# A change to a kernel

A Trainium2 kernel in raw Bass. Each change is traced through the code before it is run; then its result is given, and at the end why.

## The inputs

From the reference program:

~~~python
D_MODEL = 1024
BATCH = 1
SEQ = 256
DEPTH = 1
GRID_W = 64
CTX_LEN = 256
CHUNK = 128
RET_HEADS = 4
RET_DK = 128
RET_DV = 128
ML_HEADS = 4
ML_DH = 128
RET_W = RET_HEADS * RET_DK
RET_VW = RET_HEADS * RET_DV
ML_W = ML_HEADS * ML_DH
N_ML_GATES = 4 * ML_HEADS
FFN_HIDDEN = -((-8 * D_MODEL) // (3 * 256)) * 256
ROPE_BASE = 10000.0
EPS = 1e-6
IN_WIDTHS = (RET_W, RET_W, RET_VW, RET_VW, ML_W, ML_W, ML_W, ML_W, N_ML_GATES, D_MODEL, D_MODEL)
IN_COLS = sum(IN_WIDTHS)
DEPTH_2 = 2
NORM_EPS = 1e-6
NEG_INF = -1e30
A_HEADS = 8
A_KV_HEADS = 2
A_HEAD_DIM = 64
WINDOW = 128
A_BLOCK = 128
B_WIDTH = 512
B_GROUPS = 4
B_CHUNK = 128
C_HEADS = 8
C_Q_LORA = 384
C_KV_LORA = 256
C_NOPE = 64
C_ROPE = 32
C_V = 64
C_BLOCK = 128
D_WIDTH = 512
D_CONV = 3
N_EXPERTS = 16
EXPERT_FF = 1024
EC_FACTOR = 2
A_Q_W = A_HEADS * A_HEAD_DIM
A_KV_W = A_KV_HEADS * A_HEAD_DIM
EVEN_CTX_COLS = 2 * A_KV_W
EVEN_IN = EVEN_CTX_COLS + A_Q_W + 2 * B_WIDTH
EVEN_OUT = A_Q_W + B_WIDTH
def setup_inputs(seed=0):
    out = dict(first_inputs(seed))
    for name, value in second_inputs(seed + 1).items():
        if name != "x":
            out[name + "_2"] = value
    return out
def setup_inputs(seed=0):
    import zlib
    import numpy as np
    out = dict(_drawn_inputs(seed))
    spreads = {}
    factors = {'norm1_gain': 4.389,
     'norm2_gain': 7.098,
     'mod_b_2': 3.621,
     'norm2_g_2': 3.657,
     'ev_sink_2': 8.0,
     'ev_sgu_norm_g_2': 5.561,
     'ev_sgu_b_2': 2.891,
     'od_q_norm_g_2': 8.0,
     'od_w_uq_2': 2.916,
     'od_kv_norm_g_2': 8.0}
    for name, (base, spread) in spreads.items():
        noise = np.random.default_rng([zlib.crc32(name.encode()), seed]).standard_normal(out[name].shape)
        drawn = base * np.exp(spread * noise) if base else spread * noise
        out[name] = jnp.asarray(drawn.astype(out[name].dtype))
    for name, factor in factors.items():
        out[name] = (out[name] * factor).astype(out[name].dtype)
    return out
~~~

## The kernel

This version passes the check below. Parts that the changes do not touch are left out, as marked.

~~~python
from contextlib import ExitStack
import concourse.bass as bass
import numpy as np
from concourse import mybir
F32 = mybir.dt.float32
ACT = mybir.ActivationFunctionType
ALU = mybir.AluOpType
AX = mybir.AxisListType.X
P = 128
D = 1024
KD = D // P
N = 256
TC = N // P
HEADS = 4
FFN = 2816
KF = FFN // P
EPS = 1e-6
SLOTS = 6
E = 16
CAP = 32
FF = 1024
AH = 8
BIG = -1e30
DEPTH2 = 2
HD_SCALE = float(P) ** -0.5
C_ID, C_LE, C_GE, C_ONE, C_SWAP, C_SEL, C_IOTA, C_END = 0, 128, 256, 384, 512, 640, 644, 676
R_TS, R_ST, R_T1, R_TR, R_COS, R_SIN, R_SF, R_SB, R_END = 0, 256, 512, 768, 1024, 1280, 1536, 1538, 1540
M_COS, M_SIN, M_SWAP, M_HI, M_LO, M_END = 0, 256, 512, 640, 768, 896
V_BADA, V_BM = 0, 48
V_N1, V_N2, V_FG, V_C, V_CC = 144, 152, 160, 168, 176
V_M1, V_M2, V_FG2, V_C2, V_CC2 = 184, 200, 216, 224, 232
V_EVB, V_KV, V_QN, V_CONV, V_END = 240, 244, 246, 249, 261
V_TILES = -(-V_END // P)
def rope_table(per_head, heads):
    half = per_head // 2
    nf = per_head // 4
    inv = (10000.0 ** (-np.arange(nf, dtype=np.float32) / np.float32(nf))).astype(np.float32)
    rows = (np.arange(N) // 64).astype(np.float32)
    cols = (np.arange(N) % 64).astype(np.float32)
    ang = np.concatenate([rows[:, None] * inv, cols[:, None] * inv], axis=1).astype(np.float32)
    cos, sin = np.cos(ang).T.astype(np.float32), np.sin(ang).T.astype(np.float32)
    assert cos.shape[0] == half
    return (np.tile(np.concatenate([cos, cos]), (heads, 1)),
            np.tile(np.concatenate([-sin, sin]), (heads, 1)))
def swap_matrix(size, per_head, start=0):
    m = np.zeros((P, P), np.float32)
    half = per_head // 2
    for i in range(start, size):
        o = (i - start) % per_head
        m[i + half if o < half else i - half, i] = 1.0
    return m
# ... lines 52 to 84 left out
    def __init__(self, banks, filled, drained):
        self.banks, self.filled, self.drained = banks, filled, drained
        self.number = {}
    def new(self, job):
        assert job not in self.number, job
        self.number[job] = len(self.number)
        return self.at(job)[1]
    def at(self, job):
        n = self.number[job]
        return n % 8, n // 8 + 1
    def bank(self, job):
        return self.banks[:, self.at(job)[0], :]
    def is_free(self, job):
        b, turn = self.at(job)
        return self.drained[b], turn - 1
    def fills(self, job):
        return self.filled[self.at(job)[0]], 1
    def is_filled(self, job):
        b, turn = self.at(job)
        return self.filled[b], turn
    def is_drained(self, job):
        b, turn = self.at(job)
        return self.drained[b], turn
class Lane:
    def __init__(self, jobs, own, flag):
        self.jobs, self.own, self.flag = jobs, own, flag
        self.n, self.raised, self.last = 0, {}, None
    def steps(self):
        self.n += 1
        self.last = (self.own, self.n)
        return self.own, 1
    def raises(self, name):
        self.raised[name] = self.raised.get(name, 0) + 1
        self.last = (self.flag(name), self.raised[name])
        return self.flag(name), 1
    def frees(self, job):
        self.last = self.jobs.is_drained(job)
        return self.last[0], 1
def two_blocks(nc, t, out):
    with ExitStack() as ctx:
        def sb(name, cols):
            return ctx.enter_context(nc.sbuf_tensor(name, [P, cols], F32))
        semaphores = {}
        def flag(name):
            if name not in semaphores:
                semaphores[name] = ctx.enter_context(nc.semaphore(name))
            return semaphores[name]
        ring = ctx.enter_context(nc.sbuf_tensor("ring", [P, SLOTS, 4096], F32))
        arena = sb("arena", 16384)
        xT = ctx.enter_context(nc.sbuf_tensor("xT", [P, KD, N], F32))
        cT = ctx.enter_context(nc.sbuf_tensor("cT", [P, KD, N], F32))
        hT = ctx.enter_context(nc.sbuf_tensor("hT", [P, 2, KD, N], F32))
        const = sb("const", C_END)
        phase = sb("phase", R_END)
        vec = sb("vec", V_END)
        mod = ctx.enter_context(nc.sbuf_tensor("mod", [P, 3, 48, 2], F32))
        sil_c = ctx.enter_context(nc.sbuf_tensor("sil_c", [P, KD, 32], F32))
        modrow = sb("modrow", 512)
        small = sb("small", 232)
        banks = ctx.enter_context(nc.psum_tensor("banks", [P, 8, 512], F32))
        def carve(at, *shape):
            n = int(np.prod(shape))
            assert at + n <= 16384, (at, shape)
            v = arena[:, at:at + n]
            if len(shape) == 1:
                return v
            names = "abcd"[:len(shape)]
            return v.rearrange(f"p ({' '.join(names)}) -> p {' '.join(names)}",
                               **dict(zip(names[1:], shape[1:])))
        ident = const[:, C_ID:C_ID + P]
# ... lines 155 to 191 left out
        gcols = ctx.enter_context(nc.sbuf_tensor("gcols", [P, 4, 32 + HEADS], F32))
        wcols = ctx.enter_context(nc.sbuf_tensor("wcols", [P, TC, 32 + HEADS], F32))
# ... lines 194 to 208 left out
        e_o = carve(7168, 4, 512)
# ... lines 210 to 219 left out
        o_o = carve(8192, TC, 512)
        o_p, o_pT = carve(9216, 2, 512), carve(10240, 2, 4, P)
        o_cat = hctx
        tokens_of = carve(8192, 4, D)
        y_of = [carve(8192, 4, D), hT[:].rearrange("p a b c -> p (a b c)").rearrange("p (g n) -> p g n", g=4)]
        GT = [carve(12288, 4, N), carve(13312, 4, N)]
# ... lines 226 to 240 left out
        def rows_of(w, c0, width):
            return w.rearrange("(k p) n -> p k n", p=P)[:, :, c0:c0 + width]
        def block_of(name, *parts):
            blocks.append((name, parts))
        def w8(name, w, c0, width):
            block_of(name, (0, (KD, width), rows_of(w, c0, width)))
# ... lines 247 to 298 left out
        jobs = Jobs(banks, filled, drained)
        arrived = [flag(f"weights_in_slot_{s}") for s in range(SLOTS)]
        XJ = 7
# ... lines 302 to 317 left out
        A_TILES = [(0, c, h) for c in range(TC) for h in range(AH)]
        C_TILES = [(1, c, h) for c in range(TC) for h in range(AH)]
        EVEN_TILES, ODD_TILES = A_TILES + C_TILES, A_TILES
        MODS = ([("a", b) for b in range(12)] + [("b", b) for b in range(12)] + [("c", b) for b in range(12)])
        MODL = {"a": 0, "b": 1, "c": 2}
        @block.tensor
        def _(eng):
            mm = nc.tensor.matmul
            def arrives(name):
                return arrived[index[name] % SLOTS], landed[name]
            def slot(name, width):
                return ring[:, index[name] % SLOTS, 0:4096 // width * width].rearrange("p (k n) -> p k n", n=width)
            def used(name, job):
                last_job[name] = job
            def turn(job, pieces):
                o = jobs.bank(job)
                for at, src in pieces:
                    k = src.shape[0]
                    m = src.shape[1]
                    ins = nc.tensor.transpose(o[0:m, at:at + k], src, ident[0:k, 0:k])
                return ins
# ... lines 339 to 352 left out
            def mod_cols(l, b):
                eng.wait_ge(*jobs.is_drained(f"mod_{l}{b}"))
                job = f"modT_{l}{b}"
                if jobs.new(job) > 1:
                    eng.wait_ge(*jobs.is_free(job))
                o = jobs.bank(job)
                c0 = C_SEL + (0 if l == "a" else 2)
                for c in range(4):
                    ins = mm(o[:, 2 * c:2 * c + 2], modrow[:, P * c:P * c + P], const[:, c0:c0 + 2],
                             start=True, stop=True)
                ins.then_inc(*jobs.fills(job))
            pending = []
            def mods(l, b):
                if pending:
                    mod_cols(*pending.pop())
                mod_rows(l, b)
                pending.append((l, b))
            def mods_end():
                while pending:
                    mod_cols(*pending.pop())
            def sum_squares(tag, s):
                if jobs.new(f"{tag}_ss{s}") > 1:
                    eng.wait_ge(*jobs.is_free(f"{tag}_ss{s}"))
                o = jobs.bank(f"{tag}_ss{s}")
                for k in range(KD):
                    if k % 2 == 0:
                        sum_squares.n += 1
                        eng.wait_ge(flag("squares"), sum_squares.n)
                    ins = mm(o[:, 0:N], ones, hT[:, s, k, :], start=(k == 0), stop=(k == KD - 1))
                ins.then_inc(*jobs.fills(f"{tag}_ss{s}"))
            sum_squares.n = 0
            def project(pieces):
                for dst, terms in pieces:
                    for i, (a, b) in enumerate(terms):
                        ins = mm(dst, a, b, start=(i == 0), stop=(i == len(terms) - 1))
                return ins
            def token_major(o, s, c, w):
                return [(o[:, :], [(hT[:, s, k, P * c:P * c + P], w[:, k, :]) for k in range(KD)])]
# ... lines 391 to 501 left out
            def ret_scores(h):
                job = f"rs{h}"
                if jobs.new(job) > 1:
                    eng.wait_ge(*jobs.is_free(job))
                o = jobs.bank(job)
                project([(o[:, N * s:N * s + N], [(rkT[:, h, P * s:P * s + P], rqT[:, h, :])])
                                 for s in range(TC)]).then_inc(*jobs.fills(job))
# ... lines 509 to 645 left out
            def attention(tag, tiles, scores, values):
                T = len(tiles)
                for i in range(T + 3):
                    if i < T:
                        s, c, h = tiles[i]
                        job = f"{tag}_s{i}"
                        if jobs.new(job) > 1:
                            eng.wait_ge(*jobs.is_free(job))
                        o = jobs.bank(job)
                        a, b = scores(s, c, h)
                        masked = tag == "ea" and s == 0
                        ins = mm(o[:, 0:b.shape[-1]], a, b, start=True, stop=not masked, skip_group_check=True)
                        if masked:
                            at, m = ((P, M_HI), (0, M_LO))[c]
                            ins = mm(o[:, at:at + P], ident, phase[:, m:m + P], start=False, stop=True,
                                     skip_group_check=True)
                        ins.then_inc(*jobs.fills(job))
                    if 2 <= i < T + 2:
                        j = i - 2
                        kc = 4 if tiles[j][0] == 0 else 2
                        eng.wait_ge(*jobs.is_drained(f"{tag}_s{j}"))
                        if jobs.new(f"{tag}_t{j}") > 1:
                            eng.wait_ge(*jobs.is_free(f"{tag}_t{j}"))
                        turn(f"{tag}_t{j}", [(P * q, att_p[:, j % 2, P * q:P * q + P]) for q in range(kc)]).then_inc(*jobs.fills(f"{tag}_t{j}"))
                    if i >= 3:
                        j = i - 3
                        s, c, h = tiles[j]
                        eng.wait_ge(*jobs.is_drained(f"{tag}_t{j}"))
                        job = f"{tag}_o{j}"
                        if jobs.new(job) > 1:
                            eng.wait_ge(*jobs.is_free(job))
                        o = jobs.bank(job)
                        kc = range(4) if s == 0 else range(2)
                        project([(o[:, 0:64], [(att_pT[:, j % 2, q, :], values(s, q, h)) for q in kc])]).then_inc(*jobs.fills(job))
                    if tag == "ea" and i % 3 == 1:
                        mods("c", i // 3)
                mods_end()
# ... lines 683 to 743 left out
            def e_scores(s, c, h):
                r = 64 * (h // 4)
                return (e_q[r:r + 64, h % 4, N * s + P * c:N * s + P * c + P],
                        e_k[r:r + 64, N * s:512])
# ... lines 748 to 780 left out
            def routed(l, streams, hname):
# ... lines 782 to 791 left out
                project([(o[:, E * (2 * s + c):E * (2 * s + c) + E],
                                  [(hT[:, s, k, P * c:P * c + P], rws[l][:, k, :]) for k in range(KD)])
                                 for s in streams for c in range(TC)]).then_inc(*jobs.fills(job))
                for s in streams:
                    for c in range(TC):
                        for a in range(2):
                            if jobs.new(f"th{l}{s}{c}{a}") > 1:
                                eng.wait_ge(*jobs.is_free(f"th{l}{s}{c}{a}"))
                            turn(f"th{l}{s}{c}{a}", [(P * j, hT[:, s, 4 * a + j, P * c:P * c + P]) for j in range(4)]).then_inc(*jobs.fills(f"th{l}{s}{c}{a}"))
                eng.wait_ge(flag("affinities"), l + 1)
                if jobs.new(f"at{l}") > 1:
                    eng.wait_ge(*jobs.is_free(f"at{l}"))
                turn(f"at{l}", [(P * c, affp[:, c, :]) for c in range(TC)]).then_inc(*jobs.fills(f"at{l}"))
                eng.wait_ge(flag("chosen"), l + 1)
                if jobs.new(f"mk{l}") > 1:
# ... lines 807 to 811 left out
                    eng.wait_ge(*jobs.is_free(job))
                o = jobs.bank(job)
                project([(o[:, 0:48], [(tri_le, mt[:, 0, :])]),
                                 (o[:, 48:96], [(ones, mt[:, 0, :]), (tri_le, mt[:, 1, :])])]).then_inc(*jobs.fills(job))
                for s in streams:
                    eng.wait_ge(flag("selection"), sum(len(q) for q in ([0, 1], [0])[:l]) + s + 1)
                    for k in range(KD):
                        job = f"ga{l}{s}{k}"
                        if jobs.new(job) > 1:
                            eng.wait_ge(*jobs.is_free(job))
                        o = jobs.bank(job)
                        project([(o[:, :], [(tokens_of[:, 2 * s + c, P * k:P * k + P], sel_of[2 * s][:, c, :])
                                                    for c in range(TC)])]).then_inc(*jobs.fills(job))
                for s in streams:
                    eng.wait_ge(flag("weighted"), sum(len(q) for q in ([0, 1], [0])[:l]) + s + 1)
                    for g in range(0, 4, 2):
                        if jobs.new(f"GT{l}{s}{g}") > 1:
# ... lines 829 to 831 left out
            def experts(l, G):
                M = P // G
                W = FF // G
# ... lines 835 to 837 left out
                with eng.Fori(0, 4) as g4:
                    for i in range(4):
                        e = g4 * 4 + i
                        def stage_in(which):
                            for half in range(2):
                                j = 2 * which + half
                                eng.wait_ge(arrived[at[j]], g4 * 64 + (16 * i + base[j]))
                                yield half, ring[:, at[j], :].rearrange("p (k n) -> p k n", n=FF)
                        eng.wait_ge(flag("expert_tokens"), g4 * 4 + (E * l + i + 1))
# ... lines 847 to 869 left out
            def combine(l, streams):
                eng.wait_ge(flag("y_by_act"), E * (l + 1))
                eng.wait_ge(flag("y_by_dve"), E * (l + 1))
                for s in streams:
                    for n in range(4):
                        job = f"cb{l}{s}{n}"
                        if jobs.new(job) > 1:
                            eng.wait_ge(*jobs.is_free(job))
                        o = jobs.bank(job)
                        project([(o[:, N * j:N * j + N],
                                          [(y_of[s][:, g, P * (2 * n + j):P * (2 * n + j) + P], GT[s][:, g, :])
                                           for g in range(4)]) for j in range(2)]).then_inc(*jobs.fills(job))
# ... lines 882 to 1025 left out
        def _(eng):
            def load(i):
                name, parts = blocks[i]
                for off, (a, w), src in parts:
                    dst = ring[:, i % SLOTS, 0:a * w].rearrange("p (a w) -> p a w", w=w)
                    eng.dma_start(dst[:, :, off:off + src.shape[2]], src).then_inc(arrived[i % SLOTS], 16)
            def release(i):
                if i >= SLOTS:
                    eng.wait_ge(*jobs.is_filled(last_job[blocks[i - SLOTS][0]]))
# ... lines 1035 to 1068 left out
                def part(e, j):
                    w, half = parts[j]
                    src = t[w][l][bass.ds(e, 1)] if not isinstance(e, int) else t[w][l][e:e + 1]
                    src = src.rearrange("a (k p) n -> p (a k) n", p=P)[:, 4 * half:4 * half + 4, :]
                    s = (first + j) % SLOTS
                    eng.dma_start(ring[:, s, :].rearrange("p (k n) -> p k n", n=FF), src).then_inc(arrived[s], 16)
# ... lines 1075 to 1083 left out
            def after_experts(l, lo, hi, done):
                for i in range(lo, hi):
                    j = i - first_experts[l] - 6 * E
                    if j < SLOTS:
                        eng.wait_ge(flag("experts_pe"), XJ * E * (l + 1) - XJ + done[j])
                    else:
                        release(i)
                    load(i)
            done = experts(0)
            eng.wait_ge(flag("att_out_even"), 1)
            eng.dma_start(phase[:, 0:M_END], t["const_odd"]).then_inc(flag("odd_consts_in"), 16)
            after_experts(0, index["ock"], first_experts[1], done)
            experts(1)
# ... lines 1097 to 1101 left out
        def flat(a):
            names = "abcd"[:len(a.shape) - 1]
            return a.rearrange(f"p {' '.join(names)} -> p ({' '.join(names)})") if len(names) > 1 else a
        def columns(a, n):
            return a.unsqueeze(2).broadcast_to((a.shape[0], a.shape[1], n))
        def over(a, n):
            return a.unsqueeze(1).broadcast_to((a.shape[0], n, a.shape[1]))
        def shift_of(L, which, c, k):
            return mod[:, L, KD * which + k, c:c + 1]
        x_junk = carve(15648, P)
        def x_slots(l):
            return carve(0, E, KD, CAP * (2 - l))
        @block.scalar
        def _(eng):
            act = Lane(jobs, flag("act_done"), flag)
            A = nc.scalar.activation
            def mod_copy(l, b):
                eng.wait_ge(*jobs.is_filled(f"mod_{l}{b}"))
                o = jobs.bank(f"mod_{l}{b}")
                A(modrow[:], o[:, :], ACT.Copy).then_inc(*act.frees(f"mod_{l}{b}"))
            def squares(s, src, residuals=None):
                eng.wait_ge(*act.last)
                for a in range(4):
                    for job in (residuals[a] if residuals else ()):
                        eng.wait_ge(*jobs.is_drained(job))
                    A(hT[:, s, 2 * a:2 * a + 2], src[:, 2 * a:2 * a + 2], ACT.Square).then_inc(*act.raises("squares"))
            def stds(tag, s, width=N, n=D):
                eng.wait_ge(*jobs.is_filled(f"{tag}_ss{s}"))
                o = jobs.bank(f"{tag}_ss{s}")
                eng.wait_ge(*act.last)
                A(o[:, 0:width], o[:, 0:width], ACT.Sqrt, scale=1.0 / n, bias=eps).then_inc(*act.raises("std"))
            def affine(tag, s, L, c, which, hname):
                eng.wait_ge(*jobs.is_drained(f"{tag}_ss{s}"))
                for k in range(KD // 2):
                    ins = A(hT[:, s, k, :], hT[:, s, k, :], ACT.Identity, scale=gainA[:, s, k:k + 1],
                            bias=shift_of(L, which, c, k))
                ins.then_inc(*act.raises(hname))
            eng.wait_ge(flag("small_set"), 1)
            eng.wait_ge(*jobs.is_drained(f"vec{V_TILES - 1}"))
# ... lines 1141 to 1143 left out
            for a in range(4):
                eng.wait_ge(*jobs.is_filled(f"xt0{a}"))
                o = jobs.bank(f"xt0{a}")
                A(xT[:, 2 * a:2 * a + 2, :], o[:, :].rearrange("p (b n) -> p b n", b=2), ACT.Copy).then_inc(*act.frees(f"xt0{a}"))
            for a in range(4):
                eng.wait_ge(*jobs.is_drained(f"xt1{a}"))
# ... lines 1150 to 1156 left out
            affine("n1", 0, 0, 0, 0, "h1_0")
            def log_sigmoid_part(dst, x, flagged):
                eng.wait_ge(*act.last)
                A(dst, x, ACT.Abs).then_inc(*act.steps())
                eng.wait_ge(*act.last)
                A(dst, dst, ACT.Exp, scale=-1.0).then_inc(*act.steps())
                eng.wait_ge(*act.last)
                A(dst, dst, ACT.Ln, bias=ones[0:dst.shape[0], 0:1]).then_inc(*act.raises(flagged))
            eng.wait_ge(flag("decay_in"), 16)
            log_sigmoid_part(segs[:, 0:8], lg, "log1p")
# ... lines 1167 to 1169 left out
            for i, s in enumerate((1, 0)):
# ... lines 1171 to 1176 left out
                else:
                    A(rG[0:64, :], rG[0:64, :], ACT.Exp, scale=-1.0).then_inc(*act.raises("row_exp"))
            for n, dst in (("rk", rkT), ("rv", rv), ("mk", mkT), ("mv", mv)):
                for c in range(TC):
# ... lines 1181 to 1230 left out
            def ml_exps(h):
                if h >= 2:
                    eng.wait_ge(*jobs.is_filled(f"mo{h - 2}1"))
                for d in range(2):
                    job = f"cr{h}{d}"
                    eng.wait_ge(*jobs.is_filled(job))
                    o = jobs.bank(job)
                    eng.wait_ge(flag("ml_w"), 2 * h + d + 1)
                    A(q_ml[:, h % 2, d, :], o[:, 0:N], ACT.Exp, scale=-1.0,
                                bias=mc_rep[:, 32 * d + h:32 * d + h + 1]).then_inc(*act.frees(job))
                    A(p_ml[:, h % 2, d, :], p_ml[:, h % 2, d, :], ACT.Exp, scale=-1.0).then_inc(*act.raises("ml_weighted"))
            def ml_abs(h):
                for c in range(TC):
                    eng.wait_ge(*jobs.is_filled(f"mo{h}{c}"))
                    o = jobs.bank(f"mo{h}{c}")
                    eng.wait_ge(*act.last)
                    A(dn[:, (2 * h + c) % 4, :], o[:, 0:258].rearrange("p (d n) -> p d n", d=2)[:, :, P],
                               ACT.Abs).then_inc(*act.raises("abs_den"))
# ... lines 1249 to 1303 left out
            def attention(tag, tiles, p, pT, scale, with_sink):
                T = len(tiles)
                for i in range(T + 3):
                    if 2 <= i < T + 2:
                        j = i - 2
                        eng.wait_ge(*jobs.is_filled(f"{tag}_t{j}"))
                        o = jobs.bank(f"{tag}_t{j}")
                        kc = 4 if tiles[j][0] == 0 else 2
                        if j >= 2:
                            eng.wait_ge(*jobs.is_filled(f"{tag}_o{j - 2}"))
                        A(pT[:, j % 2, 0:kc, :], o[:, 0:P * kc].rearrange("p (k n) -> p k n", n=P), ACT.Copy).then_inc(*act.frees(f"{tag}_t{j}"))
                    if i < T:
                        s, c, h = tiles[i]
                        w = 512 if s == 0 else N
                        eng.wait_ge(*jobs.is_filled(f"{tag}_s{i}"))
                        o = jobs.bank(f"{tag}_s{i}")
                        if i >= 2:
                            eng.wait_ge(*jobs.is_filled(f"{tag}_t{i - 2}"))
                        eng.wait_ge(flag(f"neg_max_{tag}"), i + 1)
                        if with_sink:
                            A(att[:, i % 8, 3:4], sink[:, h:h + 1], ACT.Exp, bias=att[:, i % 8, 1:2]).then_inc(*act.steps())
                        A(p[:, i % 2, 0:w], o[:, 0:w], ACT.Exp, bias=att[:, i % 8, 1:2], scale=scale,
                                    accum_out=att[:, i % 8, 2:3]).then_inc(*act.frees(f"{tag}_s{i}"))
                    if tag == "ea" and i % 3 == 1:
                        mod_copy("c", i // 3)
# ... lines 1329 to 1332 left out
            o = jobs.bank("e_k")
            A(e_k, o[:, :], ACT.Copy).then_inc(*act.frees("e_k"))
            for j in range(4):
                eng.wait_ge(*jobs.is_filled(f"e_q{j}"))
                o = jobs.bank(f"e_q{j}")
                A(e_q[:, j, :], o[:, :], ACT.Copy).then_inc(*act.frees(f"e_q{j}"))
            for c in range(4):
                eng.wait_ge(*jobs.is_filled(f"eu{c}"))
# ... lines 1341 to 1347 left out
            eng.wait_ge(*act.last)
            A(lnst[:, :, 2], lnst[:, :, 2], ACT.Sqrt, scale=1.0 / 512, bias=eps).then_inc(*act.raises("sgu_std"))
            eng.wait_ge(flag("sink_in"), 16)
            attention("ea", EVEN_TILES, e_p, e_pT, 64.0 ** -0.5, True)
            for c in range(4):
                eng.wait_ge(*jobs.is_filled(f"ect{c}0"))
                o = jobs.bank(f"ect{c}0")
                A(e_cat[:, 0:4, P * c:P * c + P], o[:, :].rearrange("p (j n) -> p j n", n=P), ACT.Copy).then_inc(*act.frees(f"ect{c}0"))
            def routed(l, streams, tag, L, hname, residuals):
                for s in streams:
# ... lines 1358 to 1360 left out
                for s in streams:
                    affine(tag, s, L, s, 3, f"{hname}_{s}")
                eng.wait_ge(flag("logits"), l + 1)
                eng.wait_ge(*act.last)
                A(logit[:, 0:32 * len(streams)], logit[:, 0:32 * len(streams)], ACT.Exp).then_inc(*act.raises("router_exp"))
                for s in streams:
                    for c in range(TC):
                        eng.wait_ge(*jobs.is_filled(f"th{l}{s}{c}1"))
                        o = jobs.bank(f"th{l}{s}{c}1")
                        A(tokens_of[:, 2 * s + c, 512:1024], o[:, :], ACT.Copy).then_inc(*act.frees(f"th{l}{s}{c}1"))
                for s in streams:
                    for k in range(1, KD, 2):
                        eng.wait_ge(*jobs.is_filled(f"ga{l}{s}{k}"))
                        o = jobs.bank(f"ga{l}{s}{k}")
                        A(x_slots(l)[:, :, k, CAP * s:CAP * s + CAP], o[:, :].rearrange("p (e m) -> p e m", e=E), ACT.Copy).then_inc(*act.frees(f"ga{l}{s}{k}"))
            def experts(l, G):
                W = FF // G
                eng.wait_ge(flag("expert_tokens"), E * l + 1)
                with eng.Fori(0, 4) as g4:
                    for i in range(4):
# ... lines 1381 to 1383 left out
                        eng.wait_ge(flag("experts_pe"), n + 5)
                        A(x_gT[:, 0:W], banks[:, 2, 0:W], ACT.Copy).then_inc(flag("expert_gatedT"), 1)
                        eng.wait_ge(flag("experts_pe"), n + 7)
                        for q in range(G // 2):
# ... lines 1388 to 1405 left out
            for j in range(2):
                eng.wait_ge(*jobs.is_filled(f"ock{j}"))
                o = jobs.bank(f"ock{j}")
                A(o_ckv[:, j, :], o[:, :], ACT.Copy).then_inc(*act.frees(f"ock{j}"))
            eng.wait_ge(*jobs.is_filled("okr"))
            o = jobs.bank("okr")
            A(o_kr[64:96, :], o[64:96, :], ACT.Copy).then_inc(*act.frees("okr"))
            eng.wait_ge(*act.last)
            A(o_sq[:], o_ckv[:], ACT.Square).then_inc(*act.raises("sq_kv"))
            for j in range(3):
                eng.wait_ge(*jobs.is_filled(f"ocq{j}"))
                o = jobs.bank(f"ocq{j}")
                A(o_cq[:, j, :], o[:, 0:N], ACT.Copy).then_inc(*act.frees(f"ocq{j}"))
            for n, dst in (("ogb", o_gb), ("ogc", o_gc), ("ohh", o_hh)):
                for a in range(2):
# ... lines 1421 to 1441 left out
            for a in range(4):
                eng.wait_ge(*jobs.is_filled(f"oq{a}"))
                o = jobs.bank(f"oq{a}")
                A(flat(o_q[0:96, 2 * a:2 * a + 2, :]), o[0:96, :], ACT.Copy).then_inc(*act.frees(f"oq{a}"))
            eng.wait_ge(flag("q_normed"), 1)
            eng.wait_ge(*jobs.is_filled("oq3"))
            attention("oa", ODD_TILES, o_p, o_pT, 96.0 ** -0.5, False)
            for c in range(TC):
                eng.wait_ge(*jobs.is_filled(f"oct{c}"))
                o = jobs.bank(f"oct{c}")
                A(o_cat[:, 0:4, P * c:P * c + P], o[:, :].rearrange("p (j n) -> p j n", n=P), ACT.Copy).then_inc(*act.frees(f"oct{c}"))
            routed(1, (0,), "r1", 2, "h6", [[f"oo{a}"] for a in range(4)])
            experts(1, 4)
# ... lines 1455 to 1460 left out
            for c in range(TC):
                eng.wait_ge(*jobs.is_filled(f"out{c}0"))
                o = jobs.bank(f"out{c}0")
                A(stage[0][:, c, 0:512], o[:, :], ACT.Copy).then_inc(*act.frees(f"out{c}0"))
        @block.vector
        def _(eng):
            dve = Lane(jobs, flag("dve_done"), flag)
            V = nc.vector
            TT, TS, STT = V.tensor_tensor, V.tensor_scalar, V.scalar_tensor_tensor
            stds_seen = [0]
            def mod_evac(l, b):
                eng.wait_ge(*jobs.is_filled(f"modT_{l}{b}"))
                o = jobs.bank(f"modT_{l}{b}")
                v = V_BADA + 4 * b if l == "a" else V_BM + 48 * (MODL[l] - 1) + 4 * b
                eng.wait_ge(*dve.last)
                TT(mod[:, MODL[l], 4 * b:4 * b + 4, :], o[:, 0:8].rearrange("p (c s) -> p c s", s=2),
                             columns(vec[:, v:v + 4], 2), ALU.add).then_inc(*dve.frees(f"modT_{l}{b}"))
            def std_ready():
                stds_seen[0] += 1
                eng.wait_ge(flag("std"), stds_seen[0])
            def gains(s, L, c, which, gain):
                eng.wait_ge(*dve.last)
                STT(gainA[:, s, :], mod[:, L, KD * which:KD * which + KD, c], 1.0, vec[:, gain:gain + KD], ALU.add, ALU.mult).then_inc(*dve.steps())
            def normalise(tag, s, src, dst):
                std_ready()
                eng.wait_ge(*jobs.is_filled(f"{tag}_ss{s}"))
                o = jobs.bank(f"{tag}_ss{s}")
                eng.wait_ge(*dve.last)
                V.reciprocal(o[:, 0:N], o[:, 0:N]).then_inc(*dve.steps())
                eng.wait_ge(*dve.last)
                TT(dst, src[:], over(o[:, 0:N], KD), ALU.mult).then_inc(*dve.frees(f"{tag}_ss{s}"))
            def affine(s, L, c, which, hname):
                eng.wait_ge(*dve.last)
                for k in range(KD // 2, KD):
                    ins = TS(hT[:, s, k, :], hT[:, s, k, :], gainA[:, s, k:k + 1], shift_of(L, which, c, k),
                             ALU.mult, ALU.add)
                ins.then_inc(*dve.raises(hname))
            def residual(job, x, n0, L, which, c):
                eng.wait_ge(*jobs.is_filled(job))
                o = jobs.bank(job)
                for j in range(2):
                    ins = STT(x[:, n0 + j, :], o[:, N * j:N * j + N], mod[:, L, KD * which + n0 + j, c:c + 1],
                              x[:, n0 + j, :], ALU.mult, ALU.add)
                ins.then_inc(*dve.frees(job))
            def raise_after(name):
                eng.wait_ge(*dve.last)
                V.tensor_copy(small[:, 225:226], eps).then_inc(*dve.raises(name))
# ... lines 1508 to 1539 left out
            def fwd(a):
                return a[0:32, :]
            def bwd(a):
                return a[32:64, ::-1]
# ... lines 1544 to 1562 left out
            def unflip(dst, src):
                eng.wait_ge(*dve.last)
                V.tensor_copy(dst[0:32, :], fwd(src)).then_inc(*dve.steps())
                eng.wait_ge(*dve.last)
                V.tensor_copy(dst[32:64, :], bwd(src)).then_inc(*dve.steps())
# ... lines 1568 to 1607 left out
            def ctx_keys(m, c):
                job = f"c_{('rk', 'mk')[m]}{c}"
                eng.wait_ge(*jobs.is_filled(job))
                o = jobs.bank(job)
                for d in range(2):
                    w = src_ret[:, d, c, :] if m == 0 else wcols[:, c, 32 * d:32 * d + 4]
                    ins = TT(k_src[m][d][:, c, :].rearrange("p (h n) -> p h n", h=HEADS),
                             o[:, :].rearrange("p (h n) -> p h n", h=HEADS), columns(w, P), ALU.mult)
                ins.then_inc(*dve.frees(job))
# ... lines 1617 to 1747 left out
            for b in range(KD):
                eng.wait_ge(*jobs.is_filled(f"fo{b}"))
                o = jobs.bank(f"fo{b}")
                STT(xT[:, b, :], o[:, 0:N], mod[:, 0, 40 + b, 0:1], xT[:, b, :], ALU.mult, ALU.add).then_inc(*dve.frees(f"fo{b}"))
                if b == 0:
                    mod_evac("b", 11)
                if b == 3:
                    gains(1, 1, 1, 1, V_M1)
                    normalise("e1", 1, cT, hT[:, 1])
                    affine(1, 1, 1, 0, "h3_1_v")
            normalise("nf", 0, xT, xT[:])
            def attention(tag, tiles, scale, with_sink, dst):
                T = len(tiles)
                for i in range(T + 4):
                    if i < T:
                        s, c, h = tiles[i]
                        eng.wait_ge(*jobs.is_filled(f"{tag}_s{i}"))
                        o = jobs.bank(f"{tag}_s{i}")
                        w = 512 if s == 0 else N
                        a = att[:, i % 8, :]
                        eng.wait_ge(*dve.last)
                        V.tensor_reduce(a[:, 0:1], o[:, 0:w], AX, ALU.max).then_inc(*dve.steps())
                        eng.wait_ge(*dve.last)
                        if with_sink:
                            TS(a[:, 1:2], a[:, 0:1], -scale, neg_sink[:, h:h + 1], ALU.mult, ALU.min).then_inc(*dve.raises(f"neg_max_{tag}"))
                        else:
                            TS(a[:, 1:2], a[:, 0:1], -scale, None, ALU.mult).then_inc(*dve.raises(f"neg_max_{tag}"))
                    if i >= 4:
                        j = i - 4
                        s, c, h = tiles[j]
                        a = att[:, j % 8, :]
                        eng.wait_ge(*jobs.is_drained(f"{tag}_s{j}"))
                        if with_sink:
                            eng.wait_ge(*dve.last)
                            TT(a[:, 2:3], a[:, 2:3], a[:, 3:4], ALU.add).then_inc(*dve.steps())
                        eng.wait_ge(*dve.last)
                        V.reciprocal(a[:, 0:1], a[:, 2:3]).then_inc(*dve.steps())
                        eng.wait_ge(*jobs.is_filled(f"{tag}_o{j}"))
                        o = jobs.bank(f"{tag}_o{j}")
                        eng.wait_ge(*dve.last)
                        TS(dst[:, 2 * s + c, 64 * h:64 * h + 64], o[:, 0:64], a[:, 0:1], None, ALU.mult).then_inc(*dve.frees(f"{tag}_o{j}"))
                    if tag == "ea" and i % 3 == 1 and i > 1:
                        mod_evac("c", i // 3 - 1)
                if tag == "ea":
                    mod_evac("c", 11)
# ... lines 1793 to 1803 left out
            def rope_sum(job, x, j, count, name, rows=slice(0, P)):
                eng.wait_ge(*jobs.is_filled(job))
                o = jobs.bank(job)[rows, 0:N * j]
                if j == 2:
                    o2 = o.rearrange("p (j n) -> p j n", j=2)
                    eng.wait_ge(*dve.last)
                    TT(o2, o2, over(sinA[rows, :], 2), ALU.mult).then_inc(*dve.steps())
                else:
                    eng.wait_ge(*dve.last)
                    TT(o, o, sinA[rows, :], ALU.mult).then_inc(*dve.steps())
                    o2 = o
                eng.wait_ge(flag(f"cos_{name}"), count)
                eng.wait_ge(*dve.last)
                TT(x, x, o2, ALU.add).then_inc(*dve.frees(job))
                raise_after(f"rope_{name}")
            rope_sum("esw0", e_k[:, 0:N], 1, 1, "even")
# ... lines 1820 to 1823 left out
            eng.wait_ge(*dve.last)
            TS(lnst[:, :, 1], lnst[:, :, 0], -1.0 / 512, None, ALU.mult).then_inc(*dve.steps())
            for c in range(4):
                eng.wait_ge(*dve.last)
                TS(e_w[:, c, :], e_w[:, c, :], lnst[:, c, 1:2], None, ALU.add).then_inc(*dve.steps())
                eng.wait_ge(*dve.last)
                STT(e_cat[:, 0, :], e_w[:, c, :], 1.0, e_w[:, c, :], ALU.mult, ALU.mult, accum_out=lnst[:, c, 2:3]).then_inc(*dve.steps())
# ... lines 1831 to 1834 left out
            for c in range(4):
                eng.wait_ge(*dve.last)
                STT(e_w[:, c, :], e_w[:, c, :], lnst[:, c, 3:4], e_gain, ALU.mult, ALU.mult).then_inc(*dve.raises("sgu_v"))
            eng.wait_ge(flag("sink_in"), 16)
            eng.wait_ge(*dve.last)
            TS(neg_sink, sink, -1.0, None, ALU.mult).then_inc(*dve.steps())
            attention("ea", EVEN_TILES, 64.0 ** -0.5, True, e_o)
            raise_after("att_out_even")
            for c in range(4):
                eng.wait_ge(*jobs.is_filled(f"em{c}"))
                o = jobs.bank(f"em{c}")
                for g in range(4):
                    u = e_u[:, c, P * g:P * g + P]
# ... lines 1848 to 1860 left out
            def routed(l, streams, tag, L):
# ... lines 1862 to 1870 left out
                grouped = lambda a: a.rearrange("p (g e) -> p g e", e=E)
                mxr = rt4[:, 0, 0:2 * ns]
                eng.wait_ge(*dve.last)
                V.tensor_reduce(mxr, grouped(o[:, 0:m]), AX, ALU.max).then_inc(*dve.steps())
                eng.wait_ge(*dve.last)
                TT(grouped(logit[:, 0:m]), grouped(o[:, 0:m]), columns(mxr, E), ALU.subtract).then_inc(*dve.frees(f"rt{l}"))
                eng.wait_ge(*dve.last)
                V.memset(affp[:], 0.0).then_inc(*dve.steps())
                raise_after("logits")
                eng.wait_ge(flag("router_exp"), l + 1)
                eng.wait_ge(*dve.last)
                V.tensor_reduce(mxr, grouped(logit[:, 0:m]), AX, ALU.add).then_inc(*dve.steps())
                eng.wait_ge(*dve.last)
                V.reciprocal(mxr, mxr).then_inc(*dve.steps())
                affs = aff.rearrange("p s c e -> p (s c) e")
                eng.wait_ge(*dve.last)
                TT(affs[:, 0:2 * ns, :], grouped(logit[:, 0:m]), columns(mxr, E), ALU.mult).then_inc(*dve.steps())
                for s in streams:
                    eng.wait_ge(*dve.last)
                    V.tensor_copy(affp[:, :, 32 * s:32 * s + E], aff[:, s, :, :]).then_inc(*dve.steps())
                raise_after("affinities")
                for s in streams:
                    for c in range(TC):
                        eng.wait_ge(*jobs.is_filled(f"th{l}{s}{c}0"))
                        o = jobs.bank(f"th{l}{s}{c}0")
                        V.tensor_copy(tokens_of[:, 2 * s + c, 0:512], o[:, :]).then_inc(*dve.frees(f"th{l}{s}{c}0"))
                eng.wait_ge(*jobs.is_filled(f"at{l}"))
                o = jobs.bank(f"at{l}")
                eng.wait_ge(*dve.last)
                V.tensor_copy(aw[0:48, :], o[0:48, 0:N]).then_inc(*dve.frees(f"at{l}"))
                for r in range(CAP // 8):
                    eng.wait_ge(*dve.last)
# ... lines 1903 to 1905 left out
                eng.wait_ge(*dve.last)
                TS(mk[0:48, :], aw[0:48, :], -1.0, None, ALU.is_equal).then_inc(*dve.raises("chosen"))
                eng.wait_ge(*jobs.is_filled(f"mk{l}"))
                o = jobs.bank(f"mk{l}")
# ... lines 1910 to 1915 left out
                for s in streams:
                    for c in range(TC):
                        S = sel_of[2 * s][:, c, :].rearrange("p (e m) -> p e m", e=E)
                        eng.wait_ge(*dve.last)
                        TT(S, over(iota, E), columns(pm[:, c, 32 * s:32 * s + E], CAP), ALU.is_equal).then_inc(*dve.steps())
                    raise_after("selection")
                for s in streams:
                    for c in range(TC):
                        S = sel_of[2 * s][:, c, :].rearrange("p (e m) -> p e m", e=E)
                        G = sel_of[2 * s + 1][:, c, :].rearrange("p (e m) -> p e m", e=E)
# ... lines 1926 to 1940 left out
            def experts(l, G):
                W = FF // G
# ... lines 1943 to 1959 left out
            def combine(l, streams, L):
                for s in streams:
                    for n in range(4):
                        residual(f"cb{l}{s}{n}", (xT, cT)[s], 2 * n, L, 5, s)
# ... lines 1964 to 2001 left out
            eng.wait_ge(*dve.last)
            TT(o_kr[64:96, 0:N], o_kr[64:96, 0:N], o[64:96, 0:N], ALU.add).then_inc(*dve.frees("osk"))
            raise_after("kr_roped")
            eng.wait_ge(*dve.last)
            V.tensor_copy(o_k[64:96, 0:4, :], over(o_kr[64:96, :], 4)).then_inc(*dve.steps())
            raise_after("kr_copied")
            for a in range(4):
                rope_sum(f"osq{a}", o_q[0:96, 2 * a:2 * a + 2, :], 2, a + 1, "odd", slice(0, 96))
            attention("oa", ODD_TILES, 96.0 ** -0.5, False, o_o)
            raise_after("att_out_odd")
            for a in range(4):
                residual(f"oo{a}", xT, 2 * a, 2, 2, 0)
            routed(1, (0,), "r1", 2)
            experts(1, 4)
            combine(1, (0,), 2)
# ... lines 2017 to 2022 left out
        def _(eng):
            pool = Lane(jobs, flag("pool_done"), flag)
            G = nc.gpsimd
# ... lines 2026 to 2045 left out
            for i, (n, x) in enumerate((("rk", rkT), ("rq", rqT))):
                if n == "rq":
                    eng.wait_ge(flag("decays"), 1)
                    left, right = decay[:, :, 0:P], decay[:, :, 3 * P:4 * P]
                    eng.wait_ge(*pool.last)
                    G.tensor_tensor(left, left, over(tri_le, HEADS), ALU.mult).then_inc(*pool.steps())
                    eng.wait_ge(*pool.last)
                    G.tensor_tensor(right, right, over(tri_ge, HEADS), ALU.mult).then_inc(*pool.steps())
                    eng.wait_ge(*pool.last)
                    G.tensor_tensor(left, left, right, ALU.add).then_inc(*pool.steps())
                    eng.wait_ge(*pool.last)
                    G.tensor_copy(right, left).then_inc(*pool.raises("decays_whole"))
# ... lines 2058 to 2088 left out
            def chosen_tokens(l):
# ... lines 2090 to 2093 left out
                M = CAP * (2 - l)
# ... lines 2095 to 2134 left out
_INS = ["x", "c", "ctx", "c_ctx", "w_ada", "b_ada", "norm1_gain", "norm2_gain", "w_in", "mlstm_gate_bias",
# ... lines 2136 to 2139 left out
def kernel(**inputs):
# ... lines 2141 to 2146 left out
    for name, a in named.items():
        arrays[f"in_{name}_dram"] = a
        t[name] = nc.dram_tensor(f"in_{name}_dram", a.shape, mybir.dt.from_np(a.dtype), kind="ExternalInput").ap()
    out = nc.dram_tensor("out_0_dram", (1, N, D), F32, kind="ExternalOutput").ap()
# ... lines 2151 to 2154 left out
~~~

## The check

Each version is built for the chip and then run in the instruction-level simulator with its race detector on. The run must end, and the outputs must be finite and agree with the reference within bounds. A version can fail by a data race, a semaphore race, a deadlock, NaN or inf, wrong values, a read of memory that it has not written, or a refusal by the build. The simulator fills memory that was never written with NaN and refuses most reads of bytes that still belong to an earlier tile.

## Change 1, to the kernel above

~~~diff
--- before.py
+++ after.py
@@ -653,13 +653,7 @@
                             eng.wait_ge(*jobs.is_free(job))
                         o = jobs.bank(job)
                         a, b = scores(s, c, h)
-                        masked = tag == "ea" and s == 0
-                        ins = mm(o[:, 0:b.shape[-1]], a, b, start=True, stop=not masked, skip_group_check=True)
-                        if masked:
-                            at, m = ((P, M_HI), (0, M_LO))[c]
-                            ins = mm(o[:, at:at + P], ident, phase[:, m:m + P], start=False, stop=True,
-                                     skip_group_check=True)
-                        ins.then_inc(*jobs.fills(job))
+                        mm(o[:, 0:b.shape[-1]], a, b, start=True, stop=True).then_inc(*jobs.fills(job))
                     if 2 <= i < T + 2:
                         j = i - 2
                         kc = 4 if tiles[j][0] == 0 else 2
@@ -1125,13 +1119,15 @@
                     for job in (residuals[a] if residuals else ()):
                         eng.wait_ge(*jobs.is_drained(job))
                     A(hT[:, s, 2 * a:2 * a + 2], src[:, 2 * a:2 * a + 2], ACT.Square).then_inc(*act.raises("squares"))
+            norm_of = {}
             def stds(tag, s, width=N, n=D):
+                norm_of[tag, s] = len(norm_of) + 1
                 eng.wait_ge(*jobs.is_filled(f"{tag}_ss{s}"))
                 o = jobs.bank(f"{tag}_ss{s}")
                 eng.wait_ge(*act.last)
                 A(o[:, 0:width], o[:, 0:width], ACT.Sqrt, scale=1.0 / n, bias=eps).then_inc(*act.raises("std"))
             def affine(tag, s, L, c, which, hname):
-                eng.wait_ge(*jobs.is_drained(f"{tag}_ss{s}"))
+                eng.wait_ge(flag("first_normed"), norm_of[tag, s])
                 for k in range(KD // 2):
                     ins = A(hT[:, s, k, :], hT[:, s, k, :], ACT.Identity, scale=gainA[:, s, k:k + 1],
                             bias=shift_of(L, which, c, k))
@@ -1365,9 +1361,11 @@
                 A(logit[:, 0:32 * len(streams)], logit[:, 0:32 * len(streams)], ACT.Exp).then_inc(*act.raises("router_exp"))
                 for s in streams:
                     for c in range(TC):
-                        eng.wait_ge(*jobs.is_filled(f"th{l}{s}{c}1"))
-                        o = jobs.bank(f"th{l}{s}{c}1")
-                        A(tokens_of[:, 2 * s + c, 512:1024], o[:, :], ACT.Copy).then_inc(*act.frees(f"th{l}{s}{c}1"))
+                        for a in range(2):
+                            eng.wait_ge(*jobs.is_filled(f"th{l}{s}{c}{a}"))
+                            o = jobs.bank(f"th{l}{s}{c}{a}")
+                            A(tokens_of[:, 2 * s + c, 512 * a:512 * a + 512], o[:, :],
+                              ACT.Copy).then_inc(*act.frees(f"th{l}{s}{c}{a}"))
                 for s in streams:
                     for k in range(1, KD, 2):
                         eng.wait_ge(*jobs.is_filled(f"ga{l}{s}{k}"))
@@ -1488,7 +1486,8 @@
                 eng.wait_ge(*dve.last)
                 V.reciprocal(o[:, 0:N], o[:, 0:N]).then_inc(*dve.steps())
                 eng.wait_ge(*dve.last)
-                TT(dst, src[:], over(o[:, 0:N], KD), ALU.mult).then_inc(*dve.frees(f"{tag}_ss{s}"))
+                TT(dst[:, 0:4], src[:, 0:4], over(o[:, 0:N], 4), ALU.mult).then_inc(*dve.raises("first_normed"))
+                TT(dst[:, 4:8], src[:, 4:8], over(o[:, 0:N], 4), ALU.mult).then_inc(*dve.frees(f"{tag}_ss{s}"))
             def affine(s, L, c, which, hname):
                 eng.wait_ge(*dve.last)
                 for k in range(KD // 2, KD):
@@ -1756,7 +1755,7 @@
                     normalise("e1", 1, cT, hT[:, 1])
                     affine(1, 1, 1, 0, "h3_1_v")
             normalise("nf", 0, xT, xT[:])
-            def attention(tag, tiles, scale, with_sink, dst):
+            def attention(tag, tiles, scale, mask, with_sink, dst):
                 T = len(tiles)
                 for i in range(T + 4):
                     if i < T:
@@ -1765,6 +1764,10 @@
                         o = jobs.bank(f"{tag}_s{i}")
                         w = 512 if s == 0 else N
                         a = att[:, i % 8, :]
+                        if mask and s == 0:
+                            at, m = mask[c]
+                            eng.wait_ge(*dve.last)
+                            TT(o[:, at:at + P], o[:, at:at + P], m, ALU.add).then_inc(*dve.steps())
                         eng.wait_ge(*dve.last)
                         V.tensor_reduce(a[:, 0:1], o[:, 0:w], AX, ALU.max).then_inc(*dve.steps())
                         eng.wait_ge(*dve.last)
@@ -1838,7 +1841,8 @@
             eng.wait_ge(flag("sink_in"), 16)
             eng.wait_ge(*dve.last)
             TS(neg_sink, sink, -1.0, None, ALU.mult).then_inc(*dve.steps())
-            attention("ea", EVEN_TILES, 64.0 ** -0.5, True, e_o)
+            attention("ea", EVEN_TILES, 64.0 ** -0.5,
+                      [(P, phase[:, M_HI:M_HI + P]), (0, phase[:, M_LO:M_LO + P])], True, e_o)
             raise_after("att_out_even")
             for c in range(4):
                 eng.wait_ge(*jobs.is_filled(f"em{c}"))
@@ -1874,9 +1878,9 @@
                 V.tensor_reduce(mxr, grouped(o[:, 0:m]), AX, ALU.max).then_inc(*dve.steps())
                 eng.wait_ge(*dve.last)
                 TT(grouped(logit[:, 0:m]), grouped(o[:, 0:m]), columns(mxr, E), ALU.subtract).then_inc(*dve.frees(f"rt{l}"))
+                raise_after("logits")
                 eng.wait_ge(*dve.last)
                 V.memset(affp[:], 0.0).then_inc(*dve.steps())
-                raise_after("logits")
                 eng.wait_ge(flag("router_exp"), l + 1)
                 eng.wait_ge(*dve.last)
                 V.tensor_reduce(mxr, grouped(logit[:, 0:m]), AX, ALU.add).then_inc(*dve.steps())
@@ -1889,11 +1893,6 @@
                     eng.wait_ge(*dve.last)
                     V.tensor_copy(affp[:, :, 32 * s:32 * s + E], aff[:, s, :, :]).then_inc(*dve.steps())
                 raise_after("affinities")
-                for s in streams:
-                    for c in range(TC):
-                        eng.wait_ge(*jobs.is_filled(f"th{l}{s}{c}0"))
-                        o = jobs.bank(f"th{l}{s}{c}0")
-                        V.tensor_copy(tokens_of[:, 2 * s + c, 0:512], o[:, :]).then_inc(*dve.frees(f"th{l}{s}{c}0"))
                 eng.wait_ge(*jobs.is_filled(f"at{l}"))
                 o = jobs.bank(f"at{l}")
                 eng.wait_ge(*dve.last)
@@ -2007,7 +2006,7 @@
             raise_after("kr_copied")
             for a in range(4):
                 rope_sum(f"osq{a}", o_q[0:96, 2 * a:2 * a + 2, :], 2, a + 1, "odd", slice(0, 96))
-            attention("oa", ODD_TILES, 96.0 ** -0.5, False, o_o)
+            attention("oa", ODD_TILES, 96.0 ** -0.5, None, False, o_o)
             raise_after("att_out_odd")
             for a in range(4):
                 residual(f"oo{a}", xT, 2 * a, 2, 2, 0)
~~~

### Trace

1. The hunks in order.
 - PE `attention`: drops the mask matmul into the score bank; one matmul with start and stop remains.
 - ACT `stds`/`affine`: a new table `norm_of`; the wait moves from `jobs.is_drained(f"{tag}_ss{s}")` to semaphore `first_normed`.
 - ACT `routed`: copies both halves `th{l}{s}{c}0` and `...1` into `tokens_of`.
 - DVE `normalise`: the product is split into blocks 0:4 (raises `first_normed`) and 4:8 (frees the bank).
 - DVE `attention`: a mask add in the PSUM score bank, with the new argument `mask`; two call sites follow.
 - DVE `routed`: `raise_after("logits")` moves ahead of the `affp` memset; the `th...0` copies go.

2. Mask on DVE: is the operand legal and ordered? `TT(o[:, at:at + P], o[:, at:at + P], m, ALU.add)` has one PSUM input, one SBUF input and an fp32 PSUM output. The Trainium skill's PSUM page allows one PSUM tensor input and 4-byte writes. Tile 0 is (0,0,0): at=128, `M_HI`. Tile 8 has c=1: at=0, `M_LO`. Tile 16 has s=1: no add. The columns match the removed PE code. `eng.wait_ge(*jobs.is_filled(f"{tag}_s{i}"))` precedes the add, and `dve.last` orders the reduce after it. ACT's Exp waits for `neg_max_ea` at i+1, raised after the reduce. One engine at a time holds the bank.

3. Who writes `phase[:, M_HI:...]` before the DVE read? The first load is in lines left out; DVE already reads `sinA` in `rope_sum` before this attention, but the extent of that wait is not printed. The overwrite with `const_odd` waits for `att_out_even`, raised by DVE after all its mask reads, so that side closes.

4. `logits` moved: ACT's Exp needs only `logit`, written by the TT before `raise_after`, which itself waits for `dve.last`. `affp` is still zeroed before `affinities`. This one closes.

5. Split `normalise`: does ACT's half overlap the second TT? ACT's affine touches `hT[:, s, k]` for k 0..3, the region of the first TT. The second TT writes 4..7 and reads the bank, which ACT no longer touches. The gain write precedes it through `dve.last` waits. DVE's own affine waits for `dve.last`, now the drained increment of the second TT; it works on 4..7 only. The region ordering is sound if the count is right.

6. Is the count right? `norm_of[tag, s] = len(norm_of) + 1` numbers every `stds` call. `first_normed` rises once per `normalise` call. The question is whether some `stds` has no `normalise`.
 - `def stds(tag, s, width=N, n=D)` carries a width and a divisor. Block norms have width 256 and n 1024, the defaults, so the parameters serve other norms.
 - The odd block has such norms: `A(o_sq[:], o_ckv[:], ACT.Square)` raising `sq_kv`, a q norm flagged `q_normed`, gains at `V_KV` (2 columns) and `V_QN` (3 columns).
 - `normalise` cannot serve them. It fixes the width at `o[:, 0:N]` and now takes blocks 0:4 and 4:8 of its source; `o_ckv` has 2 blocks of 512 columns and `o_cq` has 3 blocks. DVE must use `std_ready()` directly there, which is why it is a separate function.
 The calls themselves are among lines left out, so this rests on the parameters and shapes.

7. Effect by number. Let K be the block norms before the latents. Up to there `stds` and `normalise` pair one for one, so the affine (`n1`, 0) waits for its own turn and the even layer runs. The kv and q calls then take K+1 and K+2 without any `first_normed` increment. In `routed(1, (0,), "r1", ...)` the `stds` entry becomes K+3, while DVE's r1 `normalise` brings `first_normed` to K+1. ACT waits for K+3. The missing increments could come only from later norms, and DVE reaches the final norm after `experts(1, 4)` and `combine(1, (0,), 2)`. These need the tokens and y of the experts, hence `h6` from this very ACT affine. The cycle is closed: ACT waits for DVE, DVE for PE, PE for ACT.

8. Tokens moved to ACT: can the PE wait on a bank that nobody drains? At l=0 the jobs are rt=0, th=1..8, at=9. Job 8 reuses bank 0, drained by DVE's subtract. Job 9 needs job 1 drained, by ACT after `router_exp`, which needs `logits` only. No cycle there.

9. Who orders ACT's `tokens_of` writes before PE's `ga` reads? The removed DVE copies were covered by `selection`, a DVE flag. Now only bank reuse orders them. At l=0, ga k=0 is about job 12 and waits for job 4, so both c for s=0 are in. At l=1 the jobs are rt=0, th=1..4, at=5, mk=6, prefix=7, ga k=0=8. Job 8 waits for job 0 (rt) only, while it reads columns 0:128 written by ACT from th jobs 1 and 3. `selection` comes from DVE, whose last ACT dependency printed is `router_exp`, raised before those copies. Nothing printed orders the pair: a data race on `tokens_of` at l=1 for k=0..2, save for anything in the partly left out `routed`.

10. Ranking. The race of step 9 lies after the r1 affine of step 7 in the second router, so it is not reached if ACT stops there. The miscounted semaphore stops on every schedule, given that the latent norms use `stds`. The forecast is a hang at the second router's affine, with the `tokens_of` race as the next candidate should the latent norms bypass `stds`.

Verdict before the run: it deadlocks (chance of passing: 6 in 100).

### Result

The version failed with a data race.

~~~text
RaceCondition: Single-core race (core 0)
READ(arena) without proper synchronization with prior op WRITE(arena) which is Activation instruction #536, but this READ is only synchronized with Activation instructions through #535.
Prior Instruction I-6257 : ACT Activation wait:S[psum_filled_3]>=61 out=[dt.float32@arena_set+8192:[[16384, 128], [1, 512]]] in=[dt.float32@banks_set+1536:[[4096, 128], [1, 512]], 0, 1, 0] func=ActivationFunctionType.Copy  update:S[psum_drained_3]++1
Current Instruction I-4163 :  PE Matmult wait:S[psum_drained_2]>=61 out=[dt.float32@banks_set+1024:[[4096, 128], [1, 512]]] in=[dt.float32@hT_set:[[4096, 128], [1, 512]], dt.float32@arena_set+8192:[[16384, 128], [1, 128]]] start_tensor_calc=True stop_tensor_calc=False tile_size=(128, 128) tile_position=(0, 0) 
~~~

## Trying a fix

Step 9 found it. The PE read of `arena`+8192 is `ga100`, job 490, waiting `psum_drained_2` at 61 for `rt1`; ACT #536 is the copy of `th1000`, job 483 on bank 3. PE needs a wait on ACT's last token copy before the gathers.

~~~diff
--- before.py
+++ after.py
@@ -810,4 +810,5 @@
                 for s in streams:
                     eng.wait_ge(flag("selection"), sum(len(q) for q in ([0, 1], [0])[:l]) + s + 1)
+                    eng.wait_ge(*jobs.is_drained(f"th{l}{s}{TC - 1}1"))
                     for k in range(KD):
                         job = f"ga{l}{s}{k}"
~~~

ACT drains each stream's token tiles in order, so the last drain covers all four copies that the gathers read. Those copies need only `router_exp` and earlier PE transposes, so no cycle arises. For s=1 at l=0 the bank may already be a turn ahead, but that increment follows the counted one. PE reaching this gather speaks against a stop at r1; a later norm count or value error remains the risk. Chance of passing: 88 in 100.

The patched version passed the check.

The run confirms that one wait per stream on ACT's last `th` copy orders the gathers (the patched version was not run on a chip). It cures the fault. The wait also covers the half `a=1`, which the gathers of k=0 to 3 do not read, so it orders slightly more than those gathers need. Nothing else of the change is undone. The wait at l=0 was not tested alone; bank reuse already ordered those reads.

## Why change 1 failed

The rule comes from the kernel's own semaphores: a reader on another engine must wait, directly or through a chain of waits, on something that is ordered after the write. Before the change, DVE made the `a=0` copies ahead of `raise_after("selection")`, so `selection` covered them. ACT's `a=1` half was covered by bank reuse at l=1: ga k=4 waits for the last th job. The Trainium skill's architecture page calls unsynchronised access by parallel engines a real hazard. A chip could therefore read stale tokens.

The trace in hindsight. Step 9 found the fault with the right jobs and the right k=0..2. Step 10 ranked it below a hang that does not exist.

Steps 6 and 7 assumed, from `def stds(tag, s, width=N, n=D)` and the latent shapes, that the kv and q norms call `stds`, then gave ACT a wait for K+3 against K+1. No printed call supports that. The printed SGU norm pointed the other way: it takes its root directly, `A(lnst[:, :, 2], lnst[:, :, 2], ACT.Sqrt, ...)`, and raises its own `sgu_std`. A default parameter shows that a function can take another width, not that it is called between the counted norms. Step 10 kept the condition, "given that the latent norms use `stds`", yet ranked the hang first, while step 9 rested on printed lines.

The runs refute the hang. The racing PE matmul follows `selection` of l=1, which waits for `router_exp`, raised by ACT only after its r1 affine. The patched version keeps every `first_normed` line and ends.

Step 3 left the load of `phase` open; the patched version keeps those mask reads and passes.

To carry over. When a copy moves to another engine, find which flag of the old engine covered its readers, then recount bank reuse separately for each layer: eight th jobs at l=0 hid what four at l=1 exposed.
